# A change to a kernel

A Trainium2 kernel in Tile. Each change is traced through the code before it is run; then its result is given, and at the end why.

## The inputs

From the reference program:

~~~python
D_MODEL = 2048
BATCH = 1
SEQ = 512
DEPTH = 2
DIFF_HEADS = 8
DIFF_QK_DIM = 64
DIFF_V_DIM = 128
DIFF_WIDTH = DIFF_HEADS * DIFF_V_DIM
MLA_HEADS = 8
MLA_Q_RANK = 512
MLA_KV_RANK = 512
MLA_NOPE_DIM = 128
MLA_ROPE_DIM = 64
MLA_V_DIM = 128
MLA_WIDTH = MLA_HEADS * MLA_V_DIM
MIX_WIDTH = DIFF_WIDTH + MLA_WIDTH
IN_SIZES = (
    DIFF_HEADS * 2 * DIFF_QK_DIM,
    DIFF_HEADS * 2 * DIFF_QK_DIM,
    DIFF_WIDTH,
    DIFF_WIDTH,
    MLA_Q_RANK,
    MLA_KV_RANK,
    MLA_ROPE_DIM,
    MLA_WIDTH,
)
IN_WIDTH = sum(IN_SIZES)
ROPE_THETA = 10000.0
NUM_BUCKETS = 32
MAX_DISTANCE = 128
BLOCK_Q = 128
EPS = 1e-6
NEG_INF = -1e30
kernel_name = "hymba_diffattn_mla_hybrid"
_drawn_inputs = setup_inputs
def setup_inputs(seed: int = 0) -> dict:
    key = jax.random.key(seed)
    ks = jax.random.split(key, 12)
    f32 = jnp.float32
    x = jax.random.normal(ks[0], (BATCH, SEQ, D_MODEL), f32)
    norm_g = 1.0 + 0.02 * jax.random.normal(ks[1], (DEPTH, D_MODEL), f32)
    w_in = jax.random.normal(ks[2], (DEPTH, D_MODEL, IN_WIDTH), f32) * D_MODEL ** -0.5
    diff_lambda = 0.1 * jax.random.normal(ks[3], (DEPTH, 4, DIFF_QK_DIM), f32)
    diff_subln_g = 1.0 + 0.02 * jax.random.normal(ks[4], (DEPTH, DIFF_V_DIM), f32)
    rel_bias_table = 0.2 * jax.random.normal(ks[5], (NUM_BUCKETS, DIFF_HEADS), f32)
    mla_q_norm_g = 1.0 + 0.02 * jax.random.normal(ks[6], (DEPTH, MLA_Q_RANK), f32)
    w_uq = jax.random.normal(ks[7], (DEPTH, MLA_Q_RANK, MLA_HEADS * (MLA_NOPE_DIM + MLA_ROPE_DIM)), f32) * MLA_Q_RANK ** -0.5
    mla_kv_norm_g = 1.0 + 0.02 * jax.random.normal(ks[8], (DEPTH, MLA_KV_RANK), f32)
    w_ukv = jax.random.normal(ks[9], (DEPTH, MLA_KV_RANK, MLA_HEADS * (MLA_NOPE_DIM + MLA_V_DIM)), f32) * MLA_KV_RANK ** -0.5
    w_out = jax.random.normal(ks[10], (DEPTH, MIX_WIDTH, D_MODEL), f32) * MIX_WIDTH ** -0.5
    final_norm_g = 1.0 + 0.02 * jax.random.normal(ks[11], (D_MODEL,), f32)
    return {"x": x, "norm_g": norm_g, "w_in": w_in, "diff_lambda": diff_lambda,
            "diff_subln_g": diff_subln_g, "rel_bias_table": rel_bias_table,
            "mla_q_norm_g": mla_q_norm_g, "w_uq": w_uq, "mla_kv_norm_g": mla_kv_norm_g,
            "w_ukv": w_ukv, "w_out": w_out, "final_norm_g": final_norm_g}
def setup_inputs(seed=0):
    import zlib
    import numpy as np
    out = dict(_drawn_inputs(seed))
    spreads = {}
    factors = {'norm_g': 3.019,
     'diff_lambda': 3.331,
     'diff_subln_g': 6.796,
     'mla_q_norm_g': 8.0,
     'mla_kv_norm_g': 8.0,
     'final_norm_g': 2.905}
    for name, (base, spread) in spreads.items():
        noise = np.random.default_rng([zlib.crc32(name.encode()), seed]).standard_normal(out[name].shape)
        drawn = base * np.exp(spread * noise) if base else spread * noise
        out[name] = __import__('jax').numpy.asarray(drawn.astype(out[name].dtype))
    for name, factor in factors.items():
        out[name] = (out[name] * factor).astype(out[name].dtype)
    return out
~~~

## The kernel

This version passes the check below. Parts that the changes do not touch are left out, as marked.

~~~python
import math
from contextlib import ExitStack
import concourse.bass as bass
import concourse.tile as tile
from concourse import mybir
from concourse.masks import make_identity
from concourse._compat import with_exitstack
F32 = mybir.dt.float32
F32R = mybir.dt.float32r
AF = mybir.ActivationFunctionType
ALU = mybir.AluOpType
AX = mybir.AxisListType
P = 128
T = 512
D = 2048
KC = D // P
DEPTH = 2
EW = 6208
C_Q, C_K, C_V, C_Z = 0, 1024, 2048, 3072
C_CQ, C_CKV, C_KR, C_ZB = 4096, 4608, 5120, 5184
EPS = 1e-6
NH = 8
MLA_SCALE = 192.0 ** -0.5
class WStream:
    def __init__(self, nc, pool, dma_ahead=2, split_ahead=1):
        self.nc, self.pool = nc, pool
        self.descs, self.raw, self.parts = [], {}, {}
        self.nd = self.ns = self.i = 0
        self.da, self.sa = dma_ahead, split_ahead
    def _dma(self, i):
        views, width, _ = self.descs[i]
        r = self.pool.tile([P, 1024], F32, tag="raw", name=f"raw{i}", bufs=2)
        for dst, src in views:
            self.nc.sync.dma_start(out=dst(r), in_=src)
        self.raw[i] = r
    def _split(self, i):
        nc = self.nc
        _, width, kind = self.descs[i]
        r = self.raw.pop(i)
        a = self.pool.tile([P, 1024], F32R, tag="whi", name=f"whi{i}", bufs=2)
        b = self.pool.tile([P, 1024], F32R, tag="wlo", name=f"wlo{i}", bufs=2)
        if kind == "kr":
            for t, k0 in ((a, 0), (b, 8)):
                tv = t.rearrange("p (k s c) -> p k s c", s=2, c=64)
                rv = r.rearrange("p (k c) -> p k c", c=64)[:, k0:k0 + 8, :]
                nc.scalar.copy(out=tv[:, :, 0, :], in_=rv)
                nc.vector.tensor_tensor(out=tv[:, :, 1, :], in0=rv, in1=tv[:, :, 0, :].bitcast(F32), op=ALU.subtract)
        elif kind == "uq":
            rv = r[:, :768].rearrange("p (j c) -> p j c", c=192)
            for o, e, c0, c1 in ((0, 512, 0, 128), (512, 768, 128, 192)):
                av = a[:, o:e].rearrange("p (j c) -> p j c", j=4)
                bv = b[:, o:e].rearrange("p (j c) -> p j c", j=4)
                nc.scalar.copy(out=av, in_=rv[:, :, c0:c1])
                nc.vector.tensor_tensor(out=bv, in0=rv[:, :, c0:c1], in1=av.bitcast(F32), op=ALU.subtract)
        else:
            nc.scalar.copy(out=a[:, :width], in_=r[:, :width])
            nc.vector.tensor_tensor(out=b[:, :width], in0=r[:, :width], in1=a[:, :width].bitcast(F32), op=ALU.subtract)
        self.parts[i] = (a, b)
    def ahead(self):
        while self.nd < min(self.i + self.da, len(self.descs)):
            self._dma(self.nd)
            self.nd += 1
        while self.ns < min(self.i + self.sa, len(self.descs)):
            self._split(self.ns)
            self.ns += 1
    def get(self, ahead=True):
        i = self.i
        self.i += 1
        if ahead:
            self.ahead()
        return self.parts.pop(i)
def run_jobs(ws, jobs, steps):
    done = s = 0
    for _, gen in jobs:
        for _ in gen():
            done += 1
            while s < len(steps) and steps[s][0] <= done:
                steps[s][1]()
                s += 1
    for _, f in steps[s:]:
        f()
@with_exitstack
def trunk(ctx, tc, x, norm_g, w_in, diff_lambda, diff_subln_g, rel_bias_table, mla_q_norm_g,
          w_uq, mla_kv_norm_g, w_ukv, w_out, final_norm_g, onehot, tables, out):
    nc = tc.nc
    x2 = x[0]
    out2 = out[0]
    sb = ctx.enter_context(tc.tile_pool(name="sb", bufs=1))
    psum = ctx.enter_context(tc.tile_pool(name="psum", bufs=1, space=bass.MemoryType.PSUM))
    dram = ctx.enter_context(tc.tile_pool(name="dram", bufs=1, space=bass.MemoryType.DRAM))
# ... lines 91 to 93 left out
    def t_(shape, dt, tag, bufs):
        uid[0] += 1
        return sb.tile(shape, dt, tag=tag, name=f"{tag}_{uid[0]}", bufs=bufs)
    def p_(tag, bufs):
        uid[0] += 1
        return psum.tile([P, T], F32, tag=tag, name=f"p{tag}_{uid[0]}", bufs=bufs)
    def tmp():
        return t_([P, T], F32, "tmp", 4)
    def f32(ap):
        return ap.bitcast(F32)
    ws = WStream(nc, sb)
    def b_half(src2d, c0, r0):
        def dst(r):
            return r.rearrange("p (k c) -> p k c", c=P)
        return ([(dst, src2d[r0:r0 + 1024, c0:c0 + P].rearrange("(k p) c -> p k c", p=P))], 1024, "std")
    def b_kouter(src2d, c0, j):
        def dst(r):
            return r.rearrange("p (k c) -> p k c", c=T)
        return ([(dst, src2d[j * 256:(j + 1) * 256, c0:c0 + T].rearrange("(k p) c -> p k c", p=P))], 1024, "std")
    def b_kr(src2d):
        def dst(r):
            return r.rearrange("p (k c) -> p k c", c=64)
        return ([(dst, src2d[:, C_KR:C_KR + 64].rearrange("(k p) c -> p k c", p=P))], 1024, "kr")
    def b_uq(src2d, j, half):
        def dst(r):
            return r[:, :768].rearrange("p (k c) -> p k c", c=384)
        return ([(dst, src2d[half * 256:(half + 1) * 256, j * 384:(j + 1) * 384].rearrange("(k p) c -> p k c", p=P))], 768, "uq")
    def b_uk(src2d, h):
        def dst(r):
            return r[:, :512].rearrange("p (k c) -> p k c", c=P)
        return ([(dst, src2d[:, h * 256:h * 256 + P].rearrange("(k p) c -> p k c", p=P))], 512, "std")
    def b_uv(src2d, q, j):
        views = []
        for k in range(2):
            def dst(r, k=k):
                return r[:, k * T:(k + 1) * T].rearrange("p (h c) -> p h c", c=P)
            row = (2 * j + k) * P
            views.append((dst, src2d[row:row + P, q * 1024:(q + 1) * 1024].rearrange("p (h c) -> p h c", c=256)[:, :, P:]))
        return (views, 1024, "std")
    ident = sb.tile([P, P], F32, name="ident")
    make_identity(nc, ident)
    ones = sb.tile([P, P], F32R, name="ones")
    ones_f = sb.tile([P, P], F32, name="ones_f")
    nc.vector.memset(ones_f, 1.0)
    nc.vector.tensor_copy(out=ones, in_=ones_f)
    NG = 32 + 16 + 8 + 8 + 2
    graw = t_([NG, P], F32, "graw", 1)
    nc.sync.dma_start(out=graw[0:32, :], in_=norm_g.rearrange("l (k p) -> (l k) p", p=P))
    nc.sync.dma_start(out=graw[32:48, :], in_=final_norm_g.rearrange("(k p) -> k p", p=P))
    nc.sync.dma_start(out=graw[48:56, :], in_=mla_q_norm_g.rearrange("l (k p) -> (l k) p", p=P))
    nc.sync.dma_start(out=graw[56:64, :], in_=mla_kv_norm_g.rearrange("l (k p) -> (l k) p", p=P))
    nc.sync.dma_start(out=graw[64:66, :], in_=diff_subln_g)
    xt = [None] * KC
    def fetch_x(k):
        xt[k] = t_([P, 4, P], F32, "mb", 8)
        nc.scalar.dma_start(out=xt[k], in_=x2[:, k * P:(k + 1) * P].rearrange("(t p) c -> p t c", p=P))
    for k in range(8):
        fetch_x(k)
    gps = p_("acc", 3)
    nc.tensor.transpose(out=gps[:, :NG], in_=graw, identity=ident[:NG, :NG])
    g = sb.tile([P, NG], F32, name="g")
    nc.vector.tensor_copy(out=g, in_=gps[:, :NG])
    def g_norm(l, k):
        return g[:, l * 16 + k:l * 16 + k + 1]
    def g_fin(k):
        return g[:, 32 + k:33 + k]
    def g_q(l, k):
        return g[:, 48 + l * 4 + k:49 + l * 4 + k]
    def g_kv(l, k):
        return g[:, 56 + l * 4 + k:57 + l * 4 + k]
    lam_init = [0.8 - 0.6 * math.exp(-0.3 * l) for l in range(DEPTH)]
    gsub = sb.tile([P, 2], F32, name="gsub")
    for l in range(DEPTH):
        nc.vector.tensor_scalar(out=gsub[:, l:l + 1], in0=g[:, 64 + l:65 + l], scalar1=1.0 - lam_init[l], scalar2=None, op0=ALU.mult)
    xres = dram.tile([DEPTH, KC, P, T], F32, name="xres")
    xh, xl = [None] * KC, [None] * KC
    def split_into(k, src, scale):
        hi = t_([P, T], F32R, f"xh{k}", 1)
        lo = t_([P, T], F32R, f"xl{k}", 1)
        if scale is None:
            nc.scalar.copy(out=hi, in_=src)
            nc.vector.tensor_tensor(out=lo, in0=src, in1=f32(hi), op=ALU.subtract)
        else:
            nc.scalar.activation(out=hi, in_=src, func=AF.Copy, scale=scale)
            nc.vector.scalar_tensor_tensor(out=lo, in0=src, scalar=scale, in1=f32(hi), op0=ALU.mult, op1=ALU.subtract)
        return hi, lo
    def load_x(k):
        ps = p_("tp", 2)
# ... lines 182 to 188 left out
        xh[k], xl[k] = split_into(k, xr, g_norm(0, k))
        square_into(xr, k, KC - 1)
    def rsqrt_of(dst, src, n):
        shape = list(dst.shape)
        u, v = (tmp(), tmp()) if shape == [P, T] else [t_(shape, F32, f"rs{i}", 1) for i in range(2)]
        nc.vector.tensor_scalar(out=u, in0=src, scalar1=1.0 / n, scalar2=EPS, op0=ALU.mult, op1=ALU.add)
        nc.scalar.activation(out=dst, in_=u, func=AF.Ln)
        nc.scalar.activation(out=dst, in_=dst, func=AF.Exp, scale=-0.5)
        nc.vector.scalar_tensor_tensor(out=v, in0=u, scalar=-0.5, in1=dst, op0=ALU.mult, op1=ALU.mult)
        nc.vector.tensor_tensor(out=v, in0=v, in1=dst, op=ALU.mult)
        nc.vector.scalar_tensor_tensor(out=dst, in0=v, scalar=1.5, in1=dst, op0=ALU.add, op1=ALU.mult)
    st = {}
    def square_into(src, i, last):
        sq = tmp() if i else t_([P, T], F32, "gate", 1)
        nc.scalar.activation(out=sq, in_=src, func=AF.Square)
        if i == 0:
            st["sq"] = sq
        else:
            nc.vector.tensor_tensor(out=st["sq"], in0=st["sq"], in1=sq, op=ALU.add)
        if i == last:
            st["sum"] = ones_sum(st["sq"])
    def ones_sum(acc):
        hi = t_([P, T], F32R, "kr", 2)
        lo = t_([P, T], F32R, "kr", 2)
        nc.scalar.copy(out=hi, in_=acc)
        nc.vector.tensor_tensor(out=lo, in0=acc, in1=f32(hi), op=ALU.subtract)
        def mm():
            ps = p_("acc", 3)
            nc.tensor.matmul(ps, ones, hi, start=True, stop=False)
            nc.tensor.matmul(ps, ones, lo, start=False, stop=True)
            return ps
        return mm
    def mm3(acc, wh, wl, rh, rl, first, last):
        nc.tensor.matmul(acc, wh, rh, start=first, stop=False)
        nc.tensor.matmul(acc, wh, rl, start=False, stop=False)
        nc.tensor.matmul(acc, wl, rh, start=False, stop=last)
    def job_proj(src2d, c0, evac):
        ws.descs += [b_half(src2d, c0, 0), b_half(src2d, c0, 1024)]
        def gen():
            acc = p_("acc", 3)
            for half in range(2):
                hi, lo = ws.get()
                for k in range(8):
                    kc = half * 8 + k
                    c = slice(k * P, (k + 1) * P)
                    mm3(acc, hi[:, c], lo[:, c], xh[kc], xl[kc], kc == 0, kc == KC - 1)
                    if kc == KC - 1:
                        evac(acc)
                    if k % 2:
                        yield
        return 8, gen
    def job_kouter(src2d, c0, evac, xload):
        ws.descs += [b_kouter(src2d, c0, j) for j in range(8)]
        def gen():
            accs = [p_("acc", 3), p_("acc", 3), p_("s", 2), p_("s", 2)]
            xload(0)
            xload(1)
            for j in range(8):
                hi, lo = ws.get()
                for kk in range(2):
                    kc = 2 * j + kk
                    if kc + 2 < KC:
                        xload(kc + 2)
                    for i in range(4):
                        c = slice(kk * T + i * P, kk * T + (i + 1) * P)
                        mm3(accs[i], hi[:, c], lo[:, c], xh[kc], xl[kc], kc == 0, kc == KC - 1)
                        if kc == KC - 1:
                            evac(i)(accs[i])
                    yield
        return 16, gen
    def job_kr(src2d, evac):
        ws.descs.append(b_kr(src2d))
        def gen():
            acc = p_("acc", 3)
            ab = ws.get()
            for kc in range(KC):
                w = ab[kc // 8][:, (kc % 8) * P:(kc % 8 + 1) * P]
                nc.tensor.matmul(acc, w, xh[kc], start=kc == 0, stop=False)
                nc.tensor.matmul(acc, w, xl[kc], start=False, stop=kc == KC - 1)
                if kc == KC - 1:
                    evac(acc)
                if kc % 4 == 3:
                    yield
        return 4, gen
    def job_uq(src2d, j, which, evacs, cin, hold):
        ws.descs += [b_uq(src2d, j, 0), b_uq(src2d, j, 1)]
        def gen():
            blocks = [None, None]
            acc = {}
            for half in range(2):
                hi, lo = ws.get()
                for w in which:
                    if half == 0:
                        acc[w] = p_(*hold[w])
                    for k in range(2):
                        kc = half * 2 + k
                        o = {"a": k * 256, "b": k * 256 + P, "r": 512 + k * P}[w]
                        hw, lw = hi[:, o:o + P], lo[:, o:o + P]
                        c = cin[kc]
                        mm3(acc[w], hw, lw, c[:, 0, :], c[:, 1, :], kc == 0, kc == 3)
                    if half == 1:
                        evacs[w](acc[w])
                    yield
        return 2 * len(which), gen
    def job_uk(src2d, h, evac, cin):
        ws.descs.append(b_uk(src2d, h))
        def gen():
            hi, lo = ws.get()
            acc = p_("acc", 3)
            for kc in range(4):
                c = cin[kc]
                w = slice(kc * P, (kc + 1) * P)
                mm3(acc, hi[:, w], lo[:, w], c[:, 0, :], c[:, 1, :], kc == 0, kc == 3)
                if kc == 3:
                    evac(acc)
                if kc % 2:
                    yield
        return 2, gen
    def job_v(blocks, parts, scaled_by):
        ws.descs += blocks
        n = 2 * len(blocks)
        def gen():
            accs = [p_("acc", 3), p_("acc", 3), p_("acc", 3), p_("o", 1)]
            v = t_([P, 2, 4 * T], F32R, "v", 1)
            for j in range(len(blocks)):
                hi, lo = ws.get()
                for kk in range(2):
                    kc = 2 * j + kk
                    xhi, xlo = parts(kc)
                    w = slice(kk * T, (kk + 1) * T)
                    for t in range(4):
                        c = slice(t * P, (t + 1) * P)
                        nc.tensor.matmul(accs[t], xhi[:, c], hi[:, w], start=kc == 0, stop=False)
                        nc.tensor.matmul(accs[t], xhi[:, c], lo[:, w], start=False, stop=False)
                        nc.tensor.matmul(accs[t], xlo[:, c], hi[:, w], start=False, stop=kc == n - 1)
                        if kc == n - 1:
                            vh, vl = v[:, 0, t * T:(t + 1) * T], v[:, 1, t * T:(t + 1) * T]
                            if scaled_by is None:
                                nc.scalar.copy(out=vh, in_=accs[t])
                                nc.vector.tensor_tensor(out=vl, in0=accs[t], in1=f32(vh), op=ALU.subtract)
                            else:
                                r = rstd[1][:, t:t + 1]
                                nc.scalar.activation(out=vh, in_=accs[t], func=AF.Copy, scale=r)
                                nc.vector.scalar_tensor_tensor(out=vl, in0=accs[t], scalar=r, in1=f32(vh), op0=ALU.mult, op1=ALU.subtract)
                        if t % 2:
                            yield
            st["v"] = v
        return 2 * n, gen
    def job_out_half(l, d, accs, ms):
        ws.descs.append(b_half(w_out[l], d * P, 1024))
        def gen():
            accs[d] = p_("acc", 3)
            hi, lo = ws.get()
            for k in range(8):
                c = slice(k * P, (k + 1) * P)
                mm3(accs[d], hi[:, c], lo[:, c], *ms[k], k == 0, False)
                if k % 2:
                    yield
        return 4, gen
    def job_out_rest(l, d, accs, ms, evac):
        ws.descs.append(b_half(w_out[l], d * P, 0))
        def gen():
            hi, lo = ws.get()
            for k in range(8):
                c = slice(k * P, (k + 1) * P)
                mm3(accs[d], hi[:, c], lo[:, c], *ms[8 + k], False, k == 7)
                if k == 7:
                    evac(accs[d])
                if k % 2:
                    yield
        return 4, gen
    def job_out_pair(l, accs, ms, evac):
        ws.descs += [b_half(w_out[l], d * P, 0) for d in range(2)]
        def gen():
            ws_ = [ws.get(), None]
            for d in range(2):
                if d:
                    ws_[1] = ws.get(False)
                for k in range(7):
                    c = slice(k * P, (k + 1) * P)
                    mm3(accs[d], ws_[d][0][:, c], ws_[d][1][:, c], *ms[8 + k], False, False)
                    if k % 2 or k == 6:
                        yield
            for d in range(2):
                c = slice(7 * P, 8 * P)
                mm3(accs[d], ws_[d][0][:, c], ws_[d][1][:, c], *ms[15], False, True)
                evac(d)(accs[d])
            ws.ahead()
            yield
        return 9, gen
    rstd = [None, None]
    def scaled(acc, dst):
        nc.vector.tensor_tensor(out=dst, in0=acc, in1=rstd[0], op=ALU.mult)
    def split2(dst, src):
        nc.scalar.copy(out=dst[:, 0, :], in_=src)
        nc.vector.tensor_tensor(out=dst[:, 1, :], in0=src, in1=f32(dst[:, 0, :]), op=ALU.subtract)
    def evac_c(lst):
        def f(acc):
            ct = t_([P, T], F32, "ma", 8)
            scaled(acc, ct)
            i = len(lst)
            lst.append(ct)
            square_into(ct, i, 3)
        return f
    def finish_c(lst, dst, gfun):
        def f():
            ps = st["sum"]()
            rc = tmp()
            rsqrt_of(rc, ps, 512)
            for i in range(4):
                cn = tmp()
                nc.vector.scalar_tensor_tensor(out=cn, in0=lst[i], scalar=gfun(i), in1=rc, op0=ALU.mult, op1=ALU.mult)
                c = t_([P, 2, T], F32R, "mb", 8)
                split2(c, cn)
                dst.append(c)
        return f
    def rope_shift(src, n):
        rot = tmp()
        for b in range(0, n, 64):
            nc.scalar.activation(out=rot[b:b + 32, :], in_=src[b + 32:b + 64, :], func=AF.Copy, scale=-1.0)
            nc.scalar.copy(out=rot[b + 32:b + 64, :], in_=src[b:b + 32, :])
        return rot
    def rope(src, n):
        rot = rope_shift(src, n)
        a = tmp()
        nc.vector.tensor_tensor(out=a[:n], in0=src[:n], in1=st["cos"][:n], op=ALU.mult)
        nc.vector.tensor_tensor(out=rot[:n], in0=rot[:n], in1=st["sin"][:n], op=ALU.mult)
        nc.vector.tensor_tensor(out=a[:n], in0=a[:n], in1=rot[:n], op=ALU.add)
        return a
    def evac_kr(acc):
        b = tmp()
        nc.scalar.copy(out=b[0:64, :], in_=acc[64:128, :])
# ... lines 421 to 426 left out
        nc.scalar.copy(out=kb[0:64, :], in_=r[0:64, :])
        nc.scalar.copy(out=ka[64:128, :], in_=r[0:64, :])
        nc.vector.tensor_tensor(out=ka[0:64, :], in0=r[0:64, :], in1=f32(kb[0:64, :]), op=ALU.subtract)
        nc.vector.tensor_tensor(out=kb[64:128, :], in0=r[0:64, :], in1=f32(kb[0:64, :]), op=ALU.subtract)
        st["kr"] = (ka, kb)
    def evac_qr(acc):
        r = rope(acc, P)
        qa = t_([P, T], F32R, "sb", 2)
        qb = t_([P, T], F32R, "sb", 2)
        nc.scalar.copy(out=qa[0:64, :], in_=r[0:64, :])
        nc.scalar.copy(out=qb[64:128, :], in_=r[64:128, :])
        nc.vector.tensor_tensor(out=qa[64:128, :], in0=r[0:64, :], in1=f32(qa[0:64, :]), op=ALU.subtract)
        nc.vector.tensor_tensor(out=qb[0:64, :], in0=r[64:128, :], in1=f32(qb[64:128, :]), op=ALU.subtract)
        st["qr"] = (qa, qb)
    def evac_qn(acc):
        q = t_([P, 2, T], F32R, "qa", 1)
        split2(q, acc)
        st["q"] = q
    def evac_kn(acc):
        k = t_([P, 3, T], F32R, "ka", 1)
        split2(k, acc)
        st["k"] = k
# ... lines 449 to 461 left out
    def evac_dq(acc):
        q = tmp()
        scaled(acc, q)
        s = t_([P, 2, T], F32R, "qa", 1)
        nc.scalar.copy(out=s[0:64, 0, :], in_=q[0:64, :])
        nc.scalar.copy(out=s[64:128, 1, :], in_=q[64:128, :])
        nc.vector.tensor_tensor(out=s[64:128, 0, :], in0=q[0:64, :], in1=f32(s[0:64, 0, :]), op=ALU.subtract)
        nc.vector.tensor_tensor(out=s[0:64, 1, :], in0=q[64:128, :], in1=f32(s[64:128, 1, :]), op=ALU.subtract)
        st["q"] = s
# ... lines 471 to 474 left out
        nc.scalar.copy(out=s[:, 2, :], in_=k)
        nc.scalar.copy(out=s[64:128, 0, :], in_=k[0:64, :])
        nc.scalar.copy(out=s[0:64, 1, :], in_=k[64:128, :])
# ... lines 478 to 480 left out
    PTW = 13 * P
    def softmax(ps, n, bias, scale, tag):
        s = t_([P, T], F32, tag, 2)
        m = t_([P, 2], F32, "m", 8)
        nc.vector.tensor_tensor_reduce(out=s[:, :n], in0=ps[:, :n], in1=bias, scale=-scale, scalar=3.0e38,
                                       op0=ALU.add, op1=ALU.min, accum_out=m[:, 0:1])
        nc.scalar.activation(out=s[:, :n], in_=s[:, :n], func=AF.Exp, scale=-1.0, bias=m[:, 0:1], accum_out=m[:, 1:2])
        nc.vector.reciprocal(out=m[:, 1:2], in_=m[:, 1:2])
        return s, m
    def transpose_w(h, qb, w):
        ps = p_("tp", 2)
        for kb in range(qb + 1):
            nc.tensor.transpose(out=ps[:, kb * P:(kb + 1) * P], in_=w[:, kb * P:(kb + 1) * P], identity=ident)
        n = (qb + 1) * P
        def view(t):
            return t.rearrange("p (b c) -> p b c", c=P)[:, qb:4 * qb + 1:3, :]
        pv = ps[:, :n].rearrange("p (b c) -> p b c", c=P)
        nc.scalar.copy(out=view(h["ph"]), in_=pv)
        nc.vector.tensor_tensor(out=view(h["pl"]), in0=pv, in1=f32(view(h["ph"])), op=ALU.subtract)
    def av(h, kb):
        if kb == 0:
            h["o"] = p_("o", 1)
# ... lines 503 to 509 left out
    def new_pt(h):
        h["ph"] = t_([P, PTW], F32R, "pth", 1)
        h["pl"] = t_([P, PTW], F32R, "ptl", 1)
    def mla_steps(hd, done):
        parity = hd % 2
        h = {"e": hd % 4}
        def s_step(qb):
            def f():
                if qb == 0:
                    h.update(q=st["q"], k=st["k"], qr=st["qr"][parity])
                n = (qb + 1) * P
                c = slice(qb * P, (qb + 1) * P)
                ps = p_("s", 2)
                q, k, qr, (ka, kb) = h["q"], h["k"], h["qr"], st["kr"]
                mm3(ps[:, :n], q[:, 0, c], q[:, 1, c], k[:, 0, :n], k[:, 1, :n], True, False)
                if parity == 0:
                    nc.tensor.matmul(ps[:, :n], qr[:, c], ka[:, :n], start=False, stop=False)
                    nc.tensor.matmul(ps[:, :n], qr[0:64, c], kb[0:64, :n], start=False, stop=True)
                else:
                    nc.tensor.matmul(ps[:, :n], qr[:, c], kb[:, :n], start=False, stop=False)
                    nc.tensor.matmul(ps[:, :n], qr[64:128, c], ka[64:128, :n], start=False, stop=True)
                s, m = softmax(ps, n, st["mask"][:, 384 - qb * P:], MLA_SCALE, "sa")
                nc.vector.tensor_scalar(out=s[:, :n], in0=s[:, :n], scalar1=m[:, 1:2], scalar2=None, op0=ALU.mult)
                h[qb] = s
            return f
        def t_step(qb):
            def f():
                if qb == 0:
                    new_pt(h)
                transpose_w(h, qb, h.pop(qb))
            return f
        def av_step(kb):
            def f():
                if kb == 0:
                    h["v"] = st["v"]
                av(h, kb)
                if kb == 3:
                    m = t_([P, T], F32, "ma", 8)
                    nc.vector.tensor_tensor(out=m, in0=h["o"], in1=st["gates"].pop(0), op=ALU.mult)
                    done(m)
            return f
        return ([(2.5, s_step(0)), (3.5, s_step(1)), (5, t_step(0)), (5.5, s_step(2)), (7, t_step(1)),
                 (7.5, s_step(3)), (9.5, t_step(2)), (11, t_step(3))],
                [(0.5 + 0.5 * kb, av_step(kb)) for kb in range(4)])
    def diff_steps(l, hd, done):
        h = {"e": hd % 4}
        def s_step(qb):
            def f():
                if qb == 0:
                    h.update(q=st["q"], k=st["k"], b=st["bias"][hd])
                n = (qb + 1) * P
                c = slice(qb * P, (qb + 1) * P)
                p0, p1 = p_("s", 2), p_("s", 2)
                q, k = h["q"], h["k"]
                nc.tensor.matmul(p0[:, :n], q[:, 0, c], k[:, 0, :n], start=True, stop=False)
                nc.tensor.matmul(p1[:, :n], q[:, 1, c], k[:, 1, :n], start=True, stop=False)
                nc.tensor.matmul(p0[:, :n], q[0:64, 0, c], k[0:64, 2, :n], start=False, stop=True)
                nc.tensor.matmul(p1[:, :n], q[64:128, 1, c], k[64:128, 2, :n], start=False, stop=True)
                bias = h["b"][:, 384 - qb * P:]
                s0, m0 = softmax(p0, n, bias, 0.125, "sa")
                s1, m1 = softmax(p1, n, bias, 0.125, "sb")
                nc.vector.tensor_scalar(out=s0[:, :n], in0=s0[:, :n], scalar1=m0[:, 1:2], scalar2=None, op0=ALU.mult)
                nc.vector.tensor_tensor(out=m1[:, 1:2], in0=m1[:, 1:2], in1=nlam[:, l:l + 1], op=ALU.mult)
                nc.vector.scalar_tensor_tensor(out=s1[:, :n], in0=s1[:, :n], scalar=m1[:, 1:2], in1=s0[:, :n], op0=ALU.mult, op1=ALU.add)
                h[qb] = s1
            return f
        def t_step(qb):
            def f():
                if qb == 0:
                    new_pt(h)
                transpose_w(h, qb, h.pop(qb))
            return f
        def av_step(kb):
            def f():
                if kb == 0:
                    h["v"] = st["v"]
                av(h, kb)
                if kb == 3:
                    sq = tmp()
                    nc.scalar.activation(out=sq, in_=h["o"], func=AF.Square)
                    h["sum"] = ones_sum(sq)
            return f
        def fin():
            ps = h["sum"]()
            r = tmp()
            rsqrt_of(r, ps, 128)
            nc.vector.scalar_tensor_tensor(out=r, in0=h["o"], scalar=gsub[:, l:l + 1], in1=r, op0=ALU.mult, op1=ALU.mult)
            m = t_([P, T], F32, "mb", 8)
            nc.vector.tensor_tensor(out=m, in0=r, in1=st["gates"].pop(0), op=ALU.mult)
            done(m)
        return ([(3, s_step(0)), (4, s_step(1)), (6, t_step(0)), (7, s_step(2)), (9, t_step(1)),
                 (10, s_step(3)), (13, t_step(2)), (15, t_step(3))],
                [(0.5 + 0.5 * kb, av_step(kb)) for kb in range(4)] + [(5, fin)])
    nlam = sb.tile([P, 2], F32, name="nlam")
    brow = dram.tile([NH, P, 640], F32, name="brow")
    st["bias"] = {}
    def small_setup():
        lp = tmp()
        nc.gpsimd.dma_start(out=lp, in_=bass.AP(tensor=diff_lambda.tensor, offset=diff_lambda.offset, ap=[[0, P], [1, 512]]))
        lv = lp.rearrange("p (l a b c) -> p l a b c", l=2, a=2, b=2)
        pr = tmp()
        prv = pr[:, :256].rearrange("p (l a c) -> p l a c", l=2, a=2)
        for l in range(2):
            nc.vector.tensor_tensor(out=prv[:, l], in0=lv[:, l, :, 0, :], in1=lv[:, l, :, 1, :], op=ALU.mult)
        es = sb.tile([P, 4], F32, name="es")
        nc.vector.reduce_sum(out=es, in_=pr[:, :256].rearrange("p (a c) -> p a c", c=64), axis=AX.X)
        nc.scalar.activation(out=es, in_=es, func=AF.Exp)
        for l in range(2):
            nc.vector.tensor_tensor(out=nlam[:, l:l + 1], in0=es[:, 2 * l + 1:2 * l + 2], in1=es[:, 2 * l:2 * l + 1], op=ALU.subtract)
            nc.vector.tensor_scalar(out=nlam[:, l:l + 1], in0=nlam[:, l:l + 1], scalar1=-lam_init[l], scalar2=None, op0=ALU.add)
        tab = sb.tile([33, NH], F32, name="tab")
        nc.gpsimd.dma_start(out=tab[0:32, :], in_=rel_bias_table)
        nc.vector.tensor_scalar(out=tab[0:32, :], in0=tab[0:32, :], scalar1=8.0, scalar2=None, op0=ALU.mult)
        nc.vector.memset(tab[32:33, :], -8.0e30)
        oh = t_([33, 640], F32, "ptl", 1)
        nc.gpsimd.dma_start(out=oh, in_=onehot)
        tv = t_([NH, 640], F32, "pth", 1)
        for o, n in ((0, 512), (512, 128)):
            ps = p_("acc", 3)
            nc.tensor.matmul(ps[:NH, :n], tab, oh[:, o:o + n], start=True, stop=True)
            nc.vector.tensor_copy(out=tv[:, o:o + n], in_=ps[:NH, :n])
        nc.gpsimd.dma_start(out=brow, in_=bass.AP(tensor=tv.tensor, offset=tv.offset, ap=[list(tv.ap[0]), [0, P], [1, 640]]))
    def load_bias(hd):
        b = t_([P, T], F32, "cs", 3)
        v = brow[hd]
        nc.gpsimd.dma_start(out=b, in_=bass.AP(tensor=v.tensor, offset=v.offset + 127, ap=[[639, P], [1, T]]))
        st["bias"][hd] = b
    def load_tables():
        for i, n in enumerate(("cos", "sin", "mask")):
            st[n] = t_([P, T], F32, "cs", 3)
            nc.gpsimd.dma_start(out=st[n], in_=tables[i])
    def stats_x():
        ps = st["sum"]()
        r = t_([P, T], F32, "rstd", 1)
        rsqrt_of(r, ps, D)
        rstd[0] = r
        r4 = t_([P, 4], F32, "rstd4", 1)
        rsqrt_of(r4, token_sums(), D)
        rstd[1] = r4
    def token_sums():
        ps = p_("acc", 3)
        for t in range(4):
            nc.tensor.matmul(ps[:, t:t + 1], st["sq"][:, t * P:(t + 1) * P], ones_f[:, 0:1], start=t == 0, stop=t == 3)
        return ps[:, 0:4]
    units = []
    def add(jobs, *steps):
        units.append((jobs, sorted((s for ss in steps for s in ss), key=lambda s: s[0])))
    ms = {}
    xnew = {}
    yt = {}
    for l in range(DEPTH):
        wi = w_in[l]
        last = l == DEPTH - 1
        cq, ckv, cqn, ckvn = [], [], [], []
        ecq, eckv = evac_c(cq), evac_c(ckv)
        def z_job(c0, wi=wi):
            return job_proj(wi, c0, evac_z)
        if l == 0:
            add([job_kouter(wi, C_CQ, lambda i, e=ecq: e, load_x)], [(14, stats_x)])
        else:
            add([job_proj(wi, C_CQ + i * P, ecq) for i in range(4)], [(3, stats_x)])
        add([job_proj(wi, C_CKV + i * P, eckv) for i in range(4)],
            [(0.5, load_tables), (4, finish_c(cq, cqn, lambda i, l=l: g_q(l, i)))],
            [(16, small_setup)] if l == 0 else [])
        add([job_kr(wi, evac_kr)], [(2, finish_c(ckv, ckvn, lambda i, l=l: g_kv(l, i)))])
        mix = [None] * 16
        def keep(i, mix=mix):
            def f(m):
                mix[i] = m
            return f
        hold = {"a": ("acc", 3), "r": ("acc", 3), "b": ("acc", 3)}
        ev = {"a": evac_qn, "r": evac_qr, "b": evac_qn}
        def q_job(h, l=l, cqn=cqn):
            return job_uq(w_uq[l], h // 2, ("a", "r") if h % 2 == 0 else ("b",), ev, cqn, hold)
        def k_job(h, l=l, ckvn=ckvn):
            return job_uk(w_ukv[l], h, evac_kn, ckvn)
        def v_mla(q, l=l, ckvn=ckvn):
            return job_v([b_uv(w_ukv[l], q, j) for j in range(2)], lambda kc: (ckvn[kc][:, 0, :], ckvn[kc][:, 1, :]), None)
        def v_diff(q, wi=wi):
            return job_v([b_kouter(wi, C_V + q * T, j) for j in range(8)], lambda kc: (xh[kc], xl[kc]), True)
        def d_jobs(h, wi=wi):
            return [job_proj(wi, C_Q + h * P, evac_dq), job_proj(wi, C_K + h * P, evac_dk)]
        add([q_job(0), k_job(0)])
        tail = []
        for h in range(NH):
            jobs = [z_job(C_ZB + h * P)] + ([v_mla(h // 4)] if h % 4 == 0 else [])
            jobs += [k_job(h + 1), q_job(h + 1)] if h < NH - 1 else d_jobs(0)
            steps, after = mla_steps(h, keep(8 + h))
            add(jobs, tail, steps)
            tail = after
        accs = {}
        mslot = {}
        def split_mix(lo, hi_, mix=mix, ms=mslot):
            def f():
                for i in range(lo, hi_):
                    e = 8 + i if i < 8 else i - 8
                    ms[i] = split_into(i, mix[e], None)
            return f
        def out_evac(d, l=l, last=last):
            def f(acc):
                r = st["res"].pop(d)
                xn = t_([P, T], F32, "ma" if d < 8 or last else "mb", 8)
                nc.vector.tensor_tensor(out=xn, in0=acc, in1=r, op=ALU.add)
                if not last:
                    nc.gpsimd.dma_start(out=xres[l + 1, d], in_=xn)
                square_into(xn, d, -1 if last else KC - 1)
                if last:
                    nc.scalar.activation(out=xn, in_=xn, func=AF.Copy, scale=g_fin(d))
                xnew[d] = xn
            return f
        def load_res(d, l=l):
            def f():
                r = t_([P, T], F32, "cs", 3)
                nc.gpsimd.dma_start(out=r, in_=xres[l, d])
                st.setdefault("res", {})[d] = r
            return f
        for h in range(NH):
            steps, after = diff_steps(l, h, keep(h))
            bias = [(0, lambda h=h: [load_bias(i) for i in ((0, 1) if h == 0 else (h + 1,)) if i < NH])]
            if h < NH - 1:
                add([z_job(C_Z + h * P)] + ([v_diff(h // 4)] if h % 4 == 0 else []) + d_jobs(h + 1), bias, tail, steps)
                tail = after
            else:
                add([z_job(C_Z + h * P), job_out_half(l, 0, accs, mslot), job_out_half(l, 1, accs, mslot)],
                    [(0, load_res(0)), (0, load_res(1)), (5, split_mix(0, 8)), (12, split_mix(8, 15))], tail, steps)
                add([job_out_pair(l, accs, mslot, out_evac)],
                    [(p, f) for p, f in after[:-1]], [(4, after[-1][1]), (4, split_mix(15, 16)), (5, load_res(2))])
        def tail_steps(d):
            def f():
                ps = p_("tp", 2)
                for t in range(4):
                    nc.tensor.transpose(out=ps[:, t * P:(t + 1) * P], in_=xnew[d][:, t * P:(t + 1) * P], identity=ident)
                half, o = divmod(d, 8)
                for t in range(4):
                    if o == 0:
                        yt[t, half] = t_([P, 1024], F32, "mb", 8)
                    eng = nc.scalar.copy if t % 2 else nc.vector.tensor_copy
                    eng(out=yt[t, half][:, o * P:(o + 1) * P], in_=ps[:, t * P:(t + 1) * P])
            return f
        def next_split(l=l):
            for k in range(KC):
                xh[k], xl[k] = split_into(k, xnew[k], g_norm(l + 1, k))
        for d in range(2, KC):
            pre = [(1, load_res(d + 1))] if d + 1 < KC else []
            post = [(2, tail_steps(d - 1))] if last else []
            if last and d == 2:
                post = [(1, tail_steps(0)), (3, tail_steps(1))]
            add([job_out_half(l, d, accs, mslot), job_out_rest(l, d, accs, mslot, out_evac(d))], pre, post)
        if not last:
            add([], [(0, next_split)])
        else:
            add([], [(0, tail_steps(KC - 1))])
    def finish():
        r = sb.tile([P, 4], F32, name="rfin")
        rsqrt_of(r, token_sums(), D)
        for half in range(2):
            for t in range(4):
                y = yt[t, half]
                if t % 2:
                    nc.scalar.activation(out=y, in_=y, func=AF.Copy, scale=r[:, t:t + 1])
                else:
                    nc.vector.tensor_scalar(out=y, in0=y, scalar1=r[:, t:t + 1], scalar2=None, op0=ALU.mult)
                nc.sync.dma_start(out=out2[t * P:(t + 1) * P, half * 1024:(half + 1) * 1024], in_=y)
    ws.ahead()
    for jobs, steps in units:
        run_jobs(ws, jobs, steps)
    finish()
_INS = ['x', 'norm_g', 'w_in', 'diff_lambda', 'diff_subln_g', 'rel_bias_table', 'mla_q_norm_g',
        'w_uq', 'mla_kv_norm_g', 'w_ukv', 'w_out', 'final_norm_g']
_OUTS = [((1, 512, 2048), 'float32')]
def _shape_constants():
    import numpy as np
# ... lines 782 to 791 left out
    inv = f(1.0) / (f(10000.0) ** (np.arange(0, 64, 2, dtype=f) / f(64)))
    ang = np.arange(T, dtype=f)[:, None] * inv[None, :].astype(f)
    ang = np.concatenate([ang, ang, ang, ang], axis=1).T
    mask = np.where(np.arange(T)[None, :] - 384 > np.arange(P)[:, None], f(-1e30), f(0))
    return onehot, np.stack([np.cos(ang), np.sin(ang), mask]).astype(f)
def kernel(**inputs):
# ... lines 798 to 806 left out
    for name, a in given:
        a = _np.ascontiguousarray(a)
        arrays[f"in_{name}_dram"] = a
        args.append(nc.dram_tensor(f"in_{name}_dram", a.shape, _mybir.dt.from_np(a.dtype), kind="ExternalInput").ap())
    for i, (shape, dtype) in enumerate(_OUTS):
        dt = _mybir.dt.from_np(_np.dtype(dtype))
        args.append(nc.dram_tensor(f"out_{i}_dram", shape, dt, kind="ExternalOutput").ap())
# ... lines 814 to 819 left out
~~~

## The check

Each version is built for the chip and then run in the instruction-level simulator with its race detector on. The run must end, and the outputs must be finite and agree with the reference within bounds. A version can fail by a data race, a semaphore race, a deadlock, NaN or inf, wrong values, a read of memory that it has not written, or a refusal by the build. The simulator fills memory that was never written with NaN and refuses most reads of bytes that still belong to an earlier tile. Tile gives a tile its slot at its first write; tiles of one tag take their slots in the order in which the code first writes them, while other ready work may be reordered; a deadlock over slots is found when the kernel is built.

## Change 1, to the kernel above

~~~diff
--- before.py
+++ after.py
@@ -45,13 +45,6 @@
                 rv = r.rearrange("p (k c) -> p k c", c=64)[:, k0:k0 + 8, :]
                 nc.scalar.copy(out=tv[:, :, 0, :], in_=rv)
                 nc.vector.tensor_tensor(out=tv[:, :, 1, :], in0=rv, in1=tv[:, :, 0, :].bitcast(F32), op=ALU.subtract)
-        elif kind == "uq":
-            rv = r[:, :768].rearrange("p (j c) -> p j c", c=192)
-            for o, e, c0, c1 in ((0, 512, 0, 128), (512, 768, 128, 192)):
-                av = a[:, o:e].rearrange("p (j c) -> p j c", j=4)
-                bv = b[:, o:e].rearrange("p (j c) -> p j c", j=4)
-                nc.scalar.copy(out=av, in_=rv[:, :, c0:c1])
-                nc.vector.tensor_tensor(out=bv, in0=rv[:, :, c0:c1], in1=av.bitcast(F32), op=ALU.subtract)
         else:
             nc.scalar.copy(out=a[:, :width], in_=r[:, :width])
             nc.vector.tensor_tensor(out=b[:, :width], in0=r[:, :width], in1=a[:, :width].bitcast(F32), op=ALU.subtract)
@@ -114,14 +107,19 @@
         def dst(r):
             return r.rearrange("p (k c) -> p k c", c=64)
         return ([(dst, src2d[:, C_KR:C_KR + 64].rearrange("(k p) c -> p k c", p=P))], 1024, "kr")
-    def b_uq(src2d, j, half):
-        def dst(r):
-            return r[:, :768].rearrange("p (k c) -> p k c", c=384)
-        return ([(dst, src2d[half * 256:(half + 1) * 256, j * 384:(j + 1) * 384].rearrange("(k p) c -> p k c", p=P))], 768, "uq")
-    def b_uk(src2d, h):
-        def dst(r):
-            return r[:, :512].rearrange("p (k c) -> p k c", c=P)
-        return ([(dst, src2d[:, h * 256:h * 256 + P].rearrange("(k p) c -> p k c", p=P))], 512, "std")
+    def uq_view(src2d, c0, n):
+        return src2d[:, c0:c0 + n].rearrange("(k p) c -> p k c", p=P)
+    def b_uq(src2d, j):
+        def part(o, n):
+            return lambda r: r.rearrange("p (k c) -> p k c", c=256)[:, :, o:o + n]
+        return ([(part(0, 192), uq_view(src2d, j * 384, 192)), (part(192, 64), uq_view(src2d, j * 384 + 320, 64))], 1024, "std")
+    def b_uk(kv2d, h, uq2d=None):
+        def dst(o):
+            return lambda r: r[:, o:o + 512].rearrange("p (k c) -> p k c", c=P)
+        views = [(dst(0), uq_view(kv2d, h * 256, P))]
+        if uq2d is not None:
+            views.append((dst(512), uq_view(uq2d, h * 192, P)))
+        return (views, 512 * len(views), "std")
     def b_uv(src2d, q, j):
         views = []
         for k in range(2):
@@ -222,17 +220,18 @@
         nc.tensor.matmul(acc, wh, rh, start=first, stop=False)
         nc.tensor.matmul(acc, wh, rl, start=False, stop=False)
         nc.tensor.matmul(acc, wl, rh, start=False, stop=last)
-    def job_proj(src2d, c0, evac):
-        ws.descs += [b_half(src2d, c0, 0), b_half(src2d, c0, 1024)]
+    def job_proj(src2d, c0, evac, halves=(0, 1)):
+        ws.descs += [b_half(src2d, c0, half * 1024) for half in halves]
         def gen():
             acc = p_("acc", 3)
-            for half in range(2):
+            for i, half in enumerate(halves):
                 hi, lo = ws.get()
                 for k in range(8):
                     kc = half * 8 + k
                     c = slice(k * P, (k + 1) * P)
-                    mm3(acc, hi[:, c], lo[:, c], xh[kc], xl[kc], kc == 0, kc == KC - 1)
-                    if kc == KC - 1:
+                    end = i == 1 and k == 7
+                    mm3(acc, hi[:, c], lo[:, c], xh[kc], xl[kc], i == 0 and k == 0, end)
+                    if end:
                         evac(acc)
                     if k % 2:
                         yield
@@ -270,40 +269,36 @@
                 if kc % 4 == 3:
                     yield
         return 4, gen
-    def job_uq(src2d, j, which, evacs, cin, hold):
-        ws.descs += [b_uq(src2d, j, 0), b_uq(src2d, j, 1)]
-        def gen():
-            blocks = [None, None]
-            acc = {}
-            for half in range(2):
-                hi, lo = ws.get()
-                for w in which:
-                    if half == 0:
-                        acc[w] = p_(*hold[w])
-                    for k in range(2):
-                        kc = half * 2 + k
-                        o = {"a": k * 256, "b": k * 256 + P, "r": 512 + k * P}[w]
-                        hw, lw = hi[:, o:o + P], lo[:, o:o + P]
-                        c = cin[kc]
-                        mm3(acc[w], hw, lw, c[:, 0, :], c[:, 1, :], kc == 0, kc == 3)
-                    if half == 1:
-                        evacs[w](acc[w])
-                    yield
-        return 2 * len(which), gen
-    def job_uk(src2d, h, evac, cin):
-        ws.descs.append(b_uk(src2d, h))
+    def job_uq(src2d, j, cin):
+        ws.descs.append(b_uq(src2d, j))
         def gen():
             hi, lo = ws.get()
-            acc = p_("acc", 3)
-            for kc in range(4):
-                c = cin[kc]
-                w = slice(kc * P, (kc + 1) * P)
-                mm3(acc, hi[:, w], lo[:, w], c[:, 0, :], c[:, 1, :], kc == 0, kc == 3)
-                if kc == 3:
-                    evac(acc)
-                if kc % 2:
-                    yield
-        return 2, gen
+            for o, evac in ((P, evac_qr), (0, evac_qn)):
+                acc = p_("acc", 3)
+                for kc in range(4):
+                    c = cin[kc]
+                    w = slice(kc * 256 + o, kc * 256 + o + P)
+                    mm3(acc, hi[:, w], lo[:, w], c[:, 0, :], c[:, 1, :], kc == 0, kc == 3)
+                    if kc == 3:
+                        evac(acc)
+                    if kc % 2:
+                        yield
+        return 4, gen
+    def job_uk(kv2d, h, ckv, uq2d=None, cq=None):
+        ws.descs.append(b_uk(kv2d, h, uq2d))
+        def gen():
+            hi, lo = ws.get()
+            for o, evac, cin in ((0, evac_kn, ckv), (512, evac_qn, cq))[:1 if uq2d is None else 2]:
+                acc = p_("acc", 3)
+                for kc in range(4):
+                    c = cin[kc]
+                    w = slice(o + kc * P, o + (kc + 1) * P)
+                    mm3(acc, hi[:, w], lo[:, w], c[:, 0, :], c[:, 1, :], kc == 0, kc == 3)
+                    if kc == 3:
+                        evac(acc)
+                    if kc % 2:
+                        yield
+        return 4, gen
     def job_v(blocks, parts, scaled_by):
         ws.descs += blocks
         n = 2 * len(blocks)
@@ -594,8 +589,9 @@
             r = tmp()
             rsqrt_of(r, ps, 128)
             nc.vector.scalar_tensor_tensor(out=r, in0=h["o"], scalar=gsub[:, l:l + 1], in1=r, op0=ALU.mult, op1=ALU.mult)
-            m = t_([P, T], F32, "mb", 8)
-            nc.vector.tensor_tensor(out=m, in0=r, in1=st["gates"].pop(0), op=ALU.mult)
+            nc.vector.tensor_tensor(out=r, in0=r, in1=st["gates"].pop(0), op=ALU.mult)
+            m = t_([P, 2, T], F32R, "mb", 8)
+            split2(m, r)
             done(m)
         return ([(3, s_step(0)), (4, s_step(1)), (6, t_step(0)), (7, s_step(2)), (9, t_step(1)),
                  (10, s_step(3)), (13, t_step(2)), (15, t_step(3))],
@@ -667,54 +663,53 @@
         if l == 0:
             add([job_kouter(wi, C_CQ, lambda i, e=ecq: e, load_x)], [(14, stats_x)])
         else:
-            add([job_proj(wi, C_CQ + i * P, ecq) for i in range(4)], [(3, stats_x)])
+            add([job_proj(wi, C_CQ + i * P, ecq, (1, 0)) for i in range(4)], [(4.5, stats_x)])
         add([job_proj(wi, C_CKV + i * P, eckv) for i in range(4)],
             [(0.5, load_tables), (4, finish_c(cq, cqn, lambda i, l=l: g_q(l, i)))],
             [(16, small_setup)] if l == 0 else [])
         add([job_kr(wi, evac_kr)], [(2, finish_c(ckv, ckvn, lambda i, l=l: g_kv(l, i)))])
         mix = [None] * 16
-        def keep(i, mix=mix):
+        mslot = {}
+        def keep(i, mix=mix, mslot=mslot):
             def f(m):
                 mix[i] = m
-            return f
-        hold = {"a": ("acc", 3), "r": ("acc", 3), "b": ("acc", 3)}
-        ev = {"a": evac_qn, "r": evac_qr, "b": evac_qn}
-        def q_job(h, l=l, cqn=cqn):
-            return job_uq(w_uq[l], h // 2, ("a", "r") if h % 2 == 0 else ("b",), ev, cqn, hold)
-        def k_job(h, l=l, ckvn=ckvn):
-            return job_uk(w_ukv[l], h, evac_kn, ckvn)
+                if i < 8:
+                    mslot[8 + i] = (m[:, 0, :], m[:, 1, :])
+            return f
+        def kq_jobs(h, l=l, cqn=cqn, ckvn=ckvn):
+            if h % 2:
+                return [job_uk(w_ukv[l], h, ckvn, w_uq[l], cqn)]
+            return [job_uk(w_ukv[l], h, ckvn), job_uq(w_uq[l], h // 2, cqn)]
         def v_mla(q, l=l, ckvn=ckvn):
             return job_v([b_uv(w_ukv[l], q, j) for j in range(2)], lambda kc: (ckvn[kc][:, 0, :], ckvn[kc][:, 1, :]), None)
         def v_diff(q, wi=wi):
             return job_v([b_kouter(wi, C_V + q * T, j) for j in range(8)], lambda kc: (xh[kc], xl[kc]), True)
         def d_jobs(h, wi=wi):
             return [job_proj(wi, C_Q + h * P, evac_dq), job_proj(wi, C_K + h * P, evac_dk)]
-        add([q_job(0), k_job(0)])
+        add(kq_jobs(0)[::-1])
         tail = []
         for h in range(NH):
             jobs = [z_job(C_ZB + h * P)] + ([v_mla(h // 4)] if h % 4 == 0 else [])
-            jobs += [k_job(h + 1), q_job(h + 1)] if h < NH - 1 else d_jobs(0)
+            jobs += kq_jobs(h + 1) if h < NH - 1 else d_jobs(0)
             steps, after = mla_steps(h, keep(8 + h))
             add(jobs, tail, steps)
             tail = after
         accs = {}
-        mslot = {}
-        def split_mix(lo, hi_, mix=mix, ms=mslot):
-            def f():
-                for i in range(lo, hi_):
-                    e = 8 + i if i < 8 else i - 8
-                    ms[i] = split_into(i, mix[e], None)
-            return f
+        def split_mix(mix=mix, ms=mslot):
+            for i in range(8):
+                ms[i] = split_into(i, mix[8 + i], None)
         def out_evac(d, l=l, last=last):
             def f(acc):
                 r = st["res"].pop(d)
-                xn = t_([P, T], F32, "ma" if d < 8 or last else "mb", 8)
+                xn = t_([P, T], F32, "ma", 8) if d < 8 or last else tmp()
                 nc.vector.tensor_tensor(out=xn, in0=acc, in1=r, op=ALU.add)
                 if not last:
                     nc.gpsimd.dma_start(out=xres[l + 1, d], in_=xn)
                 square_into(xn, d, -1 if last else KC - 1)
                 if last:
                     nc.scalar.activation(out=xn, in_=xn, func=AF.Copy, scale=g_fin(d))
+                elif d >= 8:
+                    xh[d], xl[d] = split_into(d, xn, g_norm(l + 1, d))
                 xnew[d] = xn
             return f
         def load_res(d, l=l):
@@ -731,23 +726,24 @@
                 tail = after
             else:
                 add([z_job(C_Z + h * P), job_out_half(l, 0, accs, mslot), job_out_half(l, 1, accs, mslot)],
-                    [(0, load_res(0)), (0, load_res(1)), (5, split_mix(0, 8)), (12, split_mix(8, 15))], tail, steps)
+                    [(0, load_res(0)), (0, load_res(1)), (6, split_mix)], tail, steps)
                 add([job_out_pair(l, accs, mslot, out_evac)],
-                    [(p, f) for p, f in after[:-1]], [(4, after[-1][1]), (4, split_mix(15, 16)), (5, load_res(2))])
+                    [(p, f) for p, f in after[:-1]], [(4, after[-1][1]), (5, load_res(2))])
         def tail_steps(d):
             def f():
                 ps = p_("tp", 2)
                 for t in range(4):
                     nc.tensor.transpose(out=ps[:, t * P:(t + 1) * P], in_=xnew[d][:, t * P:(t + 1) * P], identity=ident)
-                half, o = divmod(d, 8)
+                q, o = divmod(d, 4)
                 for t in range(4):
                     if o == 0:
-                        yt[t, half] = t_([P, 1024], F32, "mb", 8)
+                        i = 4 * q + t
+                        yt[t, q] = t_([P, T], F32, f"x{'hl'[i // 8]}{8 + i % 8}", 1)
                     eng = nc.scalar.copy if t % 2 else nc.vector.tensor_copy
-                    eng(out=yt[t, half][:, o * P:(o + 1) * P], in_=ps[:, t * P:(t + 1) * P])
+                    eng(out=yt[t, q][:, o * P:(o + 1) * P], in_=ps[:, t * P:(t + 1) * P])
             return f
         def next_split(l=l):
-            for k in range(KC):
+            for k in range(8):
                 xh[k], xl[k] = split_into(k, xnew[k], g_norm(l + 1, k))
         for d in range(2, KC):
             pre = [(1, load_res(d + 1))] if d + 1 < KC else []
@@ -762,14 +758,14 @@
     def finish():
         r = sb.tile([P, 4], F32, name="rfin")
         rsqrt_of(r, token_sums(), D)
-        for half in range(2):
+        for q in range(4):
             for t in range(4):
-                y = yt[t, half]
+                y = yt[t, q]
                 if t % 2:
                     nc.scalar.activation(out=y, in_=y, func=AF.Copy, scale=r[:, t:t + 1])
                 else:
                     nc.vector.tensor_scalar(out=y, in0=y, scalar1=r[:, t:t + 1], scalar2=None, op0=ALU.mult)
-                nc.sync.dma_start(out=out2[t * P:(t + 1) * P, half * 1024:(half + 1) * 1024], in_=y)
+                nc.sync.dma_start(out=out2[t * P:(t + 1) * P, q * T:(q + 1) * T], in_=y)
     ws.ahead()
     for jobs, steps in units:
         run_jobs(ws, jobs, steps)
~~~

### Trace

1. Hunks, in the diff's order.
- `_split`: the "uq" branch goes, and all such blocks take the plain `[:, :width]` split into tags whi and wlo.
- `b_uq`: one 1024-wide block per head pair with two DMA views. `b_uk` gets an optional second view at column 512, and its width is 512 or 1024.
- `job_proj`: a `halves` order. `job_uq` and `job_uk` are rewritten, with "acc" PSUM tiles taken one at a time.
- `fin`: the product stays in `r`, and `m` becomes a `[P, 2, T]` F32R tile of tag mb.
- Layer 1 runs the C_CQ projections with `(1, 0)`, and `stats_x` moves to 4.5.
- `keep` fills `mslot[8 + i]`. `kq_jobs` replaces `q_job` and `k_job`, and the first unit is `add(kq_jobs(0)[::-1])`.
- `split_mix` covers slots 0 to 7 only, at 6. `out_evac` uses `tmp()` and splits at once for d >= 8 in layer 0, and `next_split` covers 8.
- `tail_steps` and `finish`: sixteen `[P, T]` tiles in tags xh8..xh15 and xl8..xl15.

2. Is the new uq layout right? The block is 4 chunks of 256 columns. `part(0, 192)` takes w_uq columns j*384..j*384+191: the even head's 128 nope columns and its 64 rope columns. `part(192, 64)` takes j*384+320..383, the odd head's rope. The matmul with `o = P` reads chunk columns 128..255, both rope blocks; `o = 0` reads the even nope block. All 1024 columns are covered (4*192 + 4*64), and `width` is 1024. For odd h, `h * 192` gives 192, 576 and so on, the odd head's nope columns. The layout agrees with the old one.

3. Which weight block does each job receive? `ws.descs.append(...)` runs when `job_uk(...)` or `job_uq(...)` is called, outside `gen`. `get` hands blocks out strictly by index: `i = self.i; self.i += 1; return self.parts.pop(i)`. Run order must therefore equal construction order.
For h >= 1 the list of `kq_jobs(h)` is built and run in one order: uk, uq for even h; one joint block for odd h. Those agree.
For h = 0, `return [job_uk(w_ukv[l], h, ckvn), job_uq(w_uq[l], h // 2, cqn)]` evaluates `job_uk` first. With n as the next index, descs[n] is the uk block of width 512 and descs[n+1] is the uq block of width 1024. `[::-1]` then reverses the job tuples only; descs is untouched.

4. Following this at run time in layer 0: `run_jobs` starts with `job_uq`'s gen. Its `hi, lo = ws.get()` returns parts[n], made from the uk block. `_split` wrote `a[:, :512]` and `b[:, :512]` of those tiles and nothing more.
First pass, `o = P`: kc=0 reads columns 128:256, kc=1 reads 384:512, both written but holding w_ukv data. kc=2 reads 640:768 and kc=3 reads 896:1024, neither ever written in this tile. The second pass reads 512:640 and 768:896 as well.
What do these bytes hold? whi and wlo have `bufs=2`, and the blocks before (C_CKV halves, then the kr block) are 1024 wide, so both slots were filled to column 1023. Columns 512..1023 thus belong to an earlier tile, and the simulator refuses such a read.

5. Does anything hide it, such as a wider split or another writer? With `uq2d=None` the width is `512 * len(views)` = 512, and the split stops at `[:, :width]`. The raw tile's DMA also fills only `r[:, 0:512]`. Nothing else writes that tile. `job_uk` then gets parts[n+1] and reads 0:512 of w_uq columns as if they were w_ukv, finite but wrong.

6. Could a slot deadlock be met earlier, at the build? For qa and ka, each with bufs 1: in unit h, z takes 8 yields and `s_step(3)` at 7.5 is issued by done = 8. `evac_kn` comes after done = 9, `evac_qn` later still. The old readers precede the new writers. For tag sb, bufs 2, the new pair comes only before an even head, after the odd head's scores. "acc" has at most the current accumulator plus short ones.

7. mb: cqn and ckvn fill eight slots, with last uses in the jobs for head 7. The eight diff `m` tiles come later and live until the last `job_out_rest`; layer 1's cqn follows. The old `xn` tiles of d >= 8 no longer use mb, so the demand stays at eight. Sizes are 4 KiB per partition both before and after.

8. `split_mix` at 6 overwrites xh0..xh7 while `z_job(C_Z + 7*P)` runs. Half 0 reads xh0..xh7 in done 0..4, half 1 reads xh8..xh15, so nothing later needs the low eight. `job_out_half` starts after done = 8 and has slots 0..7. ms[14] comes from head 6's `fin` in the same unit. ms[15] is set at 4 in the pair unit and read only after both k < 7 loops, eight yields in.

9. `out_evac` for d >= 8 in layer 0 writes xh8..xh15, last read by the z job, since diff mixes now live in mb. `xn` from `tmp()` is read by the DMA, the square and the split in the same evacuation; `next_split` reads only d < 8, in ma. Four tmp slots rotate.

10. `job_proj` with `(1, 0)`: the start flag falls on `i == 0 and k == 0`, kc = 8, the end on i = 1, k = 7, kc = 7. The first matmul of the group clears the bits, as the Trainium skill's PSUM page requires. `stats_x` is issued at done = 5, before the first evacuation that reads `rstd[0]` and before `square_into` replaces `st["sq"]`.

11. Output tiles: i = 4q+t over 0..15 names xh8..xh15 and xl8..xl15 once each, free in the last layer. `finish` covers 4*512 columns. New matmul operands are F32R slices in SBUF. Lines left out (`evac_kr`, `evac_z`, `evac_dk`, `load_x`) do not decide any of this.

12. Weighing: the printed code gives one certain fault, the reversed first unit against the untouched descriptor order. No deadlock or illegal operand was found to stop the build. In the run, `job_uq`'s kc = 2 matmul on `hi[:, 640:768]` should be met first, as a read of an earlier tile's bytes; wrong values would be seen only at the end. The forecast is a refused read.

Verdict before the run: it reads memory that it has not written, or goes out of bounds (chance of passing: 3 in 100).

### Result

The version read memory that it had not written, or went out of bounds.

~~~text
RuntimeError: Attempt to read data for sbuf tensor whi17_1004 (id: 194) accessed memory that's potentially conflicting with
  - whi15_931 (line 40, id: 184)
~~~

## Trying a fix

Step 4 found this: `whi17_1004` is block 17, head 0's 512-column uk block (0 to 7 C_CQ, 8 to 15 C_CKV, 16 kr), and `whi15_931` is the last C_CKV half in the same one of two slots. Building uq first keeps the intended run order.

~~~diff
--- before.py
+++ after.py
@@ -687,5 +687,5 @@
         def d_jobs(h, wi=wi):
             return [job_proj(wi, C_Q + h * P, evac_dq), job_proj(wi, C_K + h * P, evac_dk)]
-        add(kq_jobs(0)[::-1])
+        add([job_uq(w_uq[l], 0, cqn), job_uk(w_ukv[l], 0, ckvn)])
         tail = []
         for h in range(NH):
~~~

List elements are evaluated left to right, so block 17 becomes the 1024-wide uq block and block 18 the uk block, in run order, in both layers. Each job then reads only columns that its own split wrote. No tile or slot is added. The remaining risk is a later fault that the refused read hid, in the slots of tags mb or xh8 to xh15; counting the readers there showed none, so a pass is likely. Chance of passing: 90 in 100.

The patched version passed the check.

The pass confirms that building uq before uk for head 0 cures the fault in the simulator; the patched version was not run on a chip. It adds no wait, keeps uq first in that unit and leaves `kq_jobs` as the change wrote it, so nothing is given up. No other printed list of jobs is built in one order and run in another. The change's other hunks passed together with it, and none was tested alone.

## Why change 1 failed

The rule comes from the code: a block gets its index when `job_uq(...)` or `job_uk(...)` is called, and `WStream.get` hands blocks out by index, so jobs must be built in the order in which they run. The check adds the ban on reading an earlier tile's bytes. Before the change, `add([q_job(0), k_job(0)])` built and ran in one order. A chip would be harmed too (not run): by the code the first query products use w_ukv and stale weights, and the first key product uses w_uq columns.

The trace in hindsight. The forecast was right, by the real cause. Steps 3, 4 and 5 decided it, and they hold. One sentence of step 6 is false, without effect on the forecast: "acc" does not hold at most the current accumulator plus short ones. `job_v` takes all three "acc" slots at once, and the output pair holds two of them while `fin` takes a third. The message confirms the pair of tiles, though not the column range that step 12 predicts. The patched version keeps every other hunk, so its pass settles for the simulator the doubts weighed in steps 6 to 11: the slots, `split_mix` at 6, the `(1, 0)` order and the output tiles. That includes uk before uq for heads 2, 4 and 6, which it leaves as the change wrote it. Step 11 sets the left-out lines aside and nothing rests on them.

To carry over. When a change reorders a list of jobs whose construction also queues shared work, such as `ws.descs`, compare construction order with run order, block by block, and compare each block's written width with the columns its taker reads.
